# A change to a kernel

A Trainium2 kernel in Tile. Each change is traced through the code before it is run; then its result is given, and at the end why.

## The inputs

From the reference program:

~~~python
D_MODEL = 1024
BATCH = 1
SEQ = 512
DEPTH = 1
DEC_BATCH = 1
DEC_SEQ = 256
PAST_LEN = 128
N_META = 16
N_ATT_HEADS = 8
ATT_DH = 64
ATT_DV = 2 * ATT_DH
ATT_QK = N_ATT_HEADS * 2 * ATT_DH
ATT_V = N_ATT_HEADS * ATT_DV
Q_BLOCK = 128
NUM_BUCKETS = 32
MAX_DISTANCE = 128
SSM_HEADS = 16
SSM_HEADDIM = 64
SSM_INNER = SSM_HEADS * SSM_HEADDIM
SSM_GROUPS = 2
SSM_STATE = 64
SSM_CONV = 7
SSM_CONV_DIM = SSM_INNER + 2 * SSM_GROUPS * SSM_STATE
CHUNK = 128
D_MIX = ATT_V + SSM_INNER
D_IN_PROJ = 2 * ATT_QK + ATT_V + SSM_INNER + SSM_CONV_DIM + 2 * SSM_HEADS
D_FF = 2816
EPS = 1e-6
kernel_name = "hymba_diffattn_ssd_macaron_encoder"
_first_inputs = setup_inputs
_narrow_inputs = setup_inputs
~~~

The reference program's inputs, by name, type and shape:

~~~text
x_prompt: float32 [1, 512, 1024]
x_sample: float32 [1, 256, 1024]
meta_tokens: float32 [16, 1024]
ffn1_norm_w: float32 [1, 1024]
ffn1_w_gate: float32 [1, 1024, 2816]
ffn1_w_up: float32 [1, 1024, 2816]
ffn1_w_down: float32 [1, 2816, 1024]
mix_norm_w: float32 [1, 1024]
w_in: float32 [1, 1024, 5408]
rel_bias: float32 [32, 8]
lambda_q1: float32 [1, 64]
lambda_k1: float32 [1, 64]
lambda_q2: float32 [1, 64]
lambda_k2: float32 [1, 64]
attn_subln_w: float32 [1, 128]
conv_w: float32 [1, 7, 1280]
conv_b: float32 [1, 1280]
dt_bias_fwd: float32 [1, 16]
dt_bias_bwd: float32 [1, 16]
a_log_fwd: float32 [1, 16]
a_log_bwd: float32 [1, 16]
ssm_d: float32 [1, 16]
ssm_norm_w: float32 [1, 1024]
w_out: float32 [1, 2048, 1024]
ffn2_norm_w: float32 [1, 1024]
ffn2_w_gate: float32 [1, 1024, 2816]
ffn2_w_up: float32 [1, 1024, 2816]
ffn2_w_down: float32 [1, 2816, 1024]
final_norm_w: float32 [1024]
~~~

## The kernel

This version passes the check below. Parts that the changes do not touch are left out, as marked.

~~~python
import math
from contextlib import ExitStack, contextmanager
import concourse.bass as bass
import concourse.tile as tile
from concourse import mybir
from concourse.masks import make_identity
F32 = mybir.dt.float32
F32R = mybir.dt.float32r
AF = mybir.ActivationFunctionType
ALU = mybir.AluOpType
PSUM = bass.MemoryType.PSUM
P = 128
D = 1024
KD = D // P
NMETA = 16
NPR = 512
NSA = 256
T1 = NMETA + NPR + NSA
T2 = NPR + NSA
FF = 2816
KF = FF // P
EPS = 1e-6
NEGBIG = -1.0e30
NH = 8
NSH = 16
SO = NMETA + NPR + 3
XW = SO + NMETA + NSA
KTILES = [(0, 112), (112, 112), (224, 112), (336, 112), (448, 80), (528, 128), (656, 128)]
RUNS = [(-527, -91, 15), (-90, -64, 14), (-63, -46, 13), (-45, -32, 12), (-31, -23, 11), (-22, -16, 10),
# ... lines 30 to 33 left out
RLO = 527
NREL = 1040
TBW = 912
LAM_INIT = 0.8 - 0.6 * math.exp(-0.0)
SUB_SC = 2.0 ** -40
SUB_MAX = 3.4028235e38 * 2.0 ** -80
MAGIC = 0x5F3759DF
I32 = mybir.dt.int32
FILL = [[2, 2, 2, 2, 1, 1, 0, 1, 0]] * 6 + [[3, 3, 3, 3, 3, 3, 1, 1, 1]] * 2
def body(tc, x_prompt, x_sample, meta_tokens, ffn1_norm_w, ffn1_w_gate, ffn1_w_up, ffn1_w_down,
# ... lines 44 to 47 left out
    V = nc.vector
    S = nc.scalar
    G = nc.gpsimd
    top = ExitStack()
    const = top.enter_context(tc.tile_pool(name="const", bufs=1))
    wp = top.enter_context(tc.tile_pool(name="wp", bufs=1))
    up = top.enter_context(tc.tile_pool(name="up", bufs=1))
    wk = top.enter_context(tc.tile_pool(name="wk", bufs=1))
    sm = top.enter_context(tc.tile_pool(name="sm", bufs=1))
    pp = top.enter_context(tc.tile_pool(name="pp", bufs=1, space=PSUM))
    dram = top.enter_context(tc.tile_pool(name="dram", bufs=1, space=bass.MemoryType.DRAM))
    def row_u():
        return up.tile([P, T1], F32R, tag="u", name="rowu", bufs=16)
    def w4(n=1056, dt=F32):
        return wk.tile([P, 1056], dt, tag="w4", name="w4", bufs=15)[:, :n]
    def w3(n=XW + 1, dt=F32):
        return wk.tile([P, XW + 1], dt, tag="w3", name="w3", bufs=16)[:, :n]
    def small(shape, name, bufs=1):
        return sm.tile(shape, F32, tag=name, name=name, bufs=bufs)
    def ps_mm():
        return pp.tile([P, 512], F32, tag="mm", name="ps_mm", bufs=2)
    def ps_x():
        return pp.tile([P, 512], F32, tag="x", name="ps_x", bufs=2)
    def ps_s():
        return pp.tile([P, 2, 512], F32, tag="S", name="ps_s", bufs=2)
    turn = [0]
    def ps_any():
        turn[0] ^= 1
        return ps_mm() if turn[0] else ps_x()
    ident = const.tile([P, P], F32, name="ident")
    make_identity(nc, ident)
    ones = const.tile([P, P], F32, name="ones")
    V.memset(ones, 1.0)
    start = const.tile([P, 1], F32, name="start")
    S.activation(start, ones[:, 0:1], AF.Silu)
    HALF1 = [(0, T1 // 2), (T1 // 2, T1 // 2)]
    HALF2 = [(0, T2 // 2), (T2 // 2, T2 // 2)]
    REAL = [(NMETA + o, n) for o, n in HALF2]
    NPAIR = KF // 2
    BOUNDS = [0, 1, 3, 5, 7, 9, NPAIR]
    plan = []
    def plan_w8(key, src, c0, ncol=256):
        plan.extend(((key, 0), src, 0, 4, c0, ncol) if i == 0 else ((key, 4), src, 4, 4, c0, ncol) for i in range(2))
    def plan_ffn(f, wg, wu, wd):
        for g in range(len(BOUNDS) - 1):
            for i, pr in enumerate(range(BOUNDS[g], BOUNDS[g + 1])):
                plan_w8((f, "g", pr), wg, pr * 256)
                plan_w8((f, "u", pr), wu, pr * 256)
                if i == 0 and g > 0:
                    plan_down(f, wd, g - 1)
        plan_down(f, wd, len(BOUNDS) - 2)
    def plan_down(f, wd, g):
        k0, k1 = 2 * BOUNDS[g], 2 * BOUNDS[g + 1]
        for cp in range(KD // 2):
            plan.append(((f, "d", g, cp), wd, k0, k1 - k0, cp * 256, 256))
    plan_ffn(1, ffn1_w_gate[0], ffn1_w_up[0], ffn1_w_down[0])
    w_in0, w_out0 = w_in[0], w_out[0]
    plan_w8("x8", w_in0, 5120)
    W_IN_AT = {"x": 4096, "q": 0, "z": 3072}
    MIX_ORDER = [("x", 0), "dt"] + [("x", i) for i in (1, 2, 3)] + [(key, i) for key in "zq" for i in range(4)]
    for key in MIX_ORDER:
        if key == "dt":
            plan_w8("dt", w_in0, 5376, 32)
        else:
            plan_w8(key, w_in0, W_IN_AT[key[0]] + 256 * key[1])
    for pr in range(4):
        for key, at in (("v", 2048), ("k", 1024)) if pr == 0 else (("k", 1024), ("v", 2048)):
            plan_w8((key, pr), w_in0, at + 256 * pr)
    OUT_K = (8, 12, 0, 4)
    for part, k0 in enumerate(OUT_K):
        for cp in range(4):
            plan.append((("o", part, cp), w_out0, k0, 4, 256 * cp, 256))
    plan_ffn(2, ffn2_w_gate[0], ffn2_w_up[0], ffn2_w_down[0])
    def split(hi, lo, src):
        a = S.copy(hi, src)
        return a, V.tensor_tensor(lo, src, hi.bitcast(F32), ALU.subtract)
    @contextmanager
    def behind(ins):
        with ExitStack() as st:
            for i in ins:
                st.enter_context(tc.issue_after(i.ins))
            yield
    NRAW, NHL = 2, 4
    class Weights:
        raw, ready = {}, {}
        n_dma = n_split = n_got = n_free = 0
        def dma(self):
            if self.n_dma >= len(plan):
                return
            key, src, k0, nk, c0, ncol = plan[self.n_dma]
            if self.n_dma in (2, 3):
                t = w4(D).rearrange("p (k f) -> p k f", k=4)
            else:
                t = wp.tile([P, 4, 256], F32, tag="wr", name="wr", bufs=NRAW)
            nc.sync.dma_start(
                out=t[:, :nk, :ncol],
                in_=src[k0 * P:(k0 + nk) * P, c0:c0 + ncol].rearrange("(k p) f -> p k f", p=P),
            )
            self.raw[self.n_dma] = t
            self.n_dma += 1
        def split(self):
            j = self.n_split
            while self.n_dma <= j:
                self.dma()
            key, _, _, nk, _, ncol = plan[j]
            raw = self.raw.pop(j)
            hi = wp.tile([P, 4, 256], F32R, tag="wh", name="wh", bufs=NHL)
            lo = wp.tile([P, 4, 256], F32R, tag="wl", name="wl", bufs=NHL)
            ins = split(hi[:, :nk, :ncol], lo[:, :nk, :ncol], raw[:, :nk, :ncol])
            if ncol == 32:
                V.tensor_copy(hi[:, :nk, 32:64], lo[:, :nk, :32].bitcast(F32))
            self.ready[key] = [(hi[:, i, :], lo[:, i, :]) for i in range(nk)]
            self.n_split += 1
            while self.n_dma < max(self.n_split, 2) + NRAW and self.n_dma < len(plan):
                self.dma()
            return ins
        def pump(self, most=1):
            while most and self.n_split < min(len(plan), self.n_free + NHL):
                self.split()
                most -= 1
        def get(self, key):
            assert plan[self.n_got][0] == key, (plan[self.n_got][0], key)
            while self.n_split <= self.n_got:
                assert self.n_split < self.n_free + NHL
                self.split()
            self.n_got += 1
            return self.ready.pop(key)
        def get8(self, key):
            return self.get((key, 0)) + self.get((key, 4))
        def free(self, n):
            self.n_free += n
    W = Weights()
    agenda = []
    def later(gen):
        agenda.append(gen)
    def done(free=0):
        W.free(free)
        W.pump()
        for g in list(agenda):
            if next(g, None) is None:
                agenda.remove(g)
    def complete(gen):
        if gen in agenda:
            agenda.remove(gen)
            for _ in gen:
                pass
    def drain():
        while agenda:
            done()
    last_mm = [None]
    def mm3(ps, a, b, start, stop):
        (ah, al), (bh, bl) = a, b
        nc.tensor.matmul(ps, ah, bh, start=start, stop=False)
        nc.tensor.matmul(ps, al, bh, start=False, stop=False)
        last_mm[0] = nc.tensor.matmul(ps, ah, bl, start=False, stop=stop)
    def cut(pair, a, b):
        return [x[:, a:b] for x in pair]
    def dense(ps, ws, m, xs, o, n, k0=0, k1=None):
        k = len(ws)
        for i in range(k0, k if k1 is None else k1):
            mm3(ps, cut(ws[i], m * P, (m + 1) * P), cut(xs[i], o, o + n), i == 0, i == k - 1)
    def rsqrt(v, name):
        shape = list(v.shape)
        r = small(shape, name + "r", 2)
        t = small(shape, name + "t")
        V.tensor_scalar(t.bitcast(I32), v.bitcast(I32), 1, None, ALU.logical_shift_right)
        V.tensor_scalar(r.bitcast(I32), t.bitcast(I32), -1.0, float(MAGIC), ALU.mult, ALU.add)
        for _ in range(3):
            V.tensor_tensor(t, r, v, ALU.mult)
            V.scalar_tensor_tensor(t, t, -0.5, r, ALU.mult, ALU.mult)
            V.scalar_tensor_tensor(r, t, 1.5, r, ALU.add, ALU.mult)
        return r
    def diags(r, tiles):
        dg = w3()
        for i, (j, n) in enumerate(tiles):
            V.tensor_scalar(dg[:n, i * P:i * P + n], ident[:n, :n], r[:n, j:j + 1], None, ALU.mult)
        return dg
    def bcast(dst, dg, tiles):
        ps = ps_x()
        c = 0
        for i, (_, n) in enumerate(tiles):
            nc.tensor.matmul(ps[:, c:c + n], ones[:n, :], dg[:n, i * P:i * P + n], start=True, stop=True)
            c += n
        S.copy(dst[:, :c], ps[:, :c])
    def add_sq(h, m, sums):
        if m == 0:
            sums.append(w3(h.shape[-1]))
            S.activation(sums[0], h, AF.Square)
        elif m < KD - 1:
            sq = w3(h.shape[-1])
            S.activation(sq, h, AF.Square)
            G.tensor_tensor(sums[0], sums[0], sq, ALU.add)
        else:
            sums.append(w3(h.shape[-1]))
            V.tensor_tensor(sums[1], h, h, ALU.mult)
    def tok_rstd(sums, n, tn, name):
        nt = n // tn
        ps = ps_x()
        for j in range(nt):
            for i, s in enumerate(sums):
                nc.tensor.matmul(ps[:tn, j:j + 1], s[:, j * tn:(j + 1) * tn], ones[:, 0:1], start=i == 0,
                                 stop=i == len(sums) - 1)
        v = small([tn, nt], name + "v", 2)
        V.tensor_scalar(v, ps[:tn, :nt], 1.0 / D, EPS, ALU.mult, ALU.add)
        return rsqrt(v, name)
    def make_u(h, w, r_bc, c0, c1, u, ks):
        n = c1 - c0
        for k in ks:
            t = w3(n)
            V.scalar_tensor_tensor(t, h[k][:, c0:c1], w[:, k:k + 1], r_bc[:, :n], ALU.mult, ALU.mult)
            split(u[k][0][:, c0:c1], u[k][1][:, c0:c1], t)
    def new_u():
        return [(row_u(), row_u()) for _ in range(KD)]
    class Norm:
        def __init__(self, h, w, halves, tn, name):
            self.__dict__.update(h=h, w=w, halves=halves, tn=tn, name=name)
            self.u = None
            self.ss = {}
            self.chains = {}
        def after(self, m, hf):
            o, n = self.halves[hf]
            add_sq(self.h[m][:, o:o + n], m, self.ss.setdefault(hf, []))
            if m == KD - 1:
                self.chains[hf] = self.chain(o, n, self.ss[hf])
                later(self.chains[hf])
        def get(self, hf):
            for i in (range(2) if hf is None else (hf,)):
                complete(self.chains[i])
            return self.u
        def chain(self, o, n, ss):
            yield 1
            if self.u is None:
                self.u = new_u()
            tiles = [(j, self.tn) for j in range(n // self.tn)]
            r = tok_rstd(ss, n, self.tn, self.name)
            dg = diags(r, tiles)
            yield 1
            r_bc = w3(n)
            bcast(r_bc, dg, tiles)
            for k in range(0, KD, 2):
                make_u(self.h, self.w, r_bc, o, o + n, self.u, (k, k + 1))
                if k < KD - 2:
                    yield 1
    def ffn(f, h, halves, u, after, first=None, last=None, rms=None):
        g_t = {}
        def gate_up(pr):
            sg = {}
            w = {}
            parts = (first or halves) if pr == 0 else halves
            end = len(parts) - 1
            def unit(which, m, i):
                o, n = parts[i]
                if which not in w:
# ... lines 301 to 325 left out
            else:
                for which in range(2):
                    for m in range(2):
                        for i in range(len(parts)):
                            unit(which, m, i)
        def d_unit(ws, k0, m, part):
            o, n = part
            ps = ps_any()
            dense(ps[:, :n], ws, m % 2, [g_t[k0 + i] for i in range(len(ws))], o, n)
            dst = h[m][:, o:o + n]
            V.scalar_tensor_tensor(dst, ps[:, :n], 0.5, dst, ALU.mult, ALU.add)
        def down(g):
            k0 = 2 * BOUNDS[g]
            if g < len(BOUNDS) - 2:
                for cp in range(KD // 2):
                    ws = W.get((f, "d", g, cp))
                    for m in (2 * cp, 2 * cp + 1):
                        for i, part in enumerate(halves):
                            d_unit(ws, k0, m, part)
                            done(1 if m % 2 and i else 0)
            else:
                ws = {}
                parts = last or halves
                for i, part in enumerate(parts):
                    for m in range(KD):
                        if m % 2 == 0 and i == 0:
                            ws[m // 2] = W.get((f, "d", g, m // 2))
                        d_unit(ws[m // 2], k0, m, part)
                        after(m, i)
                        done(1 if m % 2 and i == len(parts) - 1 else 0)
        ng = len(BOUNDS) - 1
        for g in range(ng):
            for i, pr in enumerate(range(BOUNDS[g], BOUNDS[g + 1])):
                gate_up(pr)
                if i == 0 and g > 0:
                    down(g - 1)
        down(ng - 1)
    h_d = dram.tile([KD, P, T2], F32, name="h_d")
    fv_d = dram.tile([NH, NREL], F32, name="fv_d")
    fr_d = dram.tile([NH, P, NREL], F32, name="fr_d")
    h1 = [w3(T1) for _ in range(KD)]
    toks = [(meta_tokens, NMETA, 0)]
    toks += [(x_prompt[0, i * P:(i + 1) * P, :], P, NMETA + i * P) for i in range(NPR // P)]
    toks += [(x_sample[0, i * P:(i + 1) * P, :], P, NMETA + NPR + i * P) for i in range(NSA // P)]
    prm1 = small([8, P], "prm1")
    S.dma_start(out=prm1, in_=ffn1_norm_w[0].rearrange("(k p) -> k p", p=P))
    xt = []
    def load_x(i):
        src, n, c = toks[i]
        t = w4(D)
        nc.sync.dma_start(out=t[:n], in_=src)
        xt.append(t)
# ... lines 378 to 384 left out
    n1w = const.tile([P, 8], F32, name="n1w")
    u1 = new_u()
    rms1 = w3(T1)
    PARTS = [(0, NMETA + 2 * P), (NMETA + 2 * P, 2 * P), (NMETA + 4 * P, 2 * P)]
    def put(j, c, n):
        hi, lo = cut(u1[j], c, c + n)
        src = h1[j][:, c:c + n]
        a = S.activation(hi, src, AF.Copy, scale=n1w[:, j:j + 1])
        return a, V.scalar_tensor_tensor(lo, src, n1w[:, j:j + 1], hi.bitcast(F32), ALU.mult, ALU.subtract)
    def put_h(eng, j, ps, c, n):
        if eng:
            return S.copy(h1[j][:, c:c + n], ps)
        return V.tensor_copy(h1[j][:, c:c + n], ps)
    def flip(ps, j, i):
        n = toks[i][1]
        nc.tensor.transpose(ps, xt[i][:n, j * P:(j + 1) * P], ident[:n, :n])
    def squares(tiles):
        ss = small([P, 4], "xss", 2)[:, :len(tiles)]
        V.memset(ss, 1.0)
        junk = w4(D)
        for a, i in enumerate(tiles):
            n = toks[i][1]
            ins = S.activation(junk[:n], xt[i][:n], AF.Square, accum_out=ss[:n, a:a + 1])
            yield ss, ins
    def first_norm(tiles, ss):
        n = len(tiles)
        v = small([P, 4], "xv", 2)[:, :n]
        V.tensor_scalar(v, ss, 1.0 / D, EPS, ALU.mult, ALU.add)
        at = [(a, toks[i][1]) for a, i in enumerate(tiles)]
        dg = diags(rsqrt(v, "xr"), at)
        yield 1
        bcast(rms1[:, toks[tiles[0]][2]:], dg, at)
        yield 1
    def take_x(b, ins):
        i0 = 2 * b + 1
        c = toks[i0][2]
# ... lines 421 to 439 left out
    ps = ps_s()[:, 0, :]
# ... lines 441 to 443 left out
    sq = squares([0, 1, 2])
    next(sq)
    ss, a = next(sq)
    for js in ((0, 1, 2), (3, 4, 5), (6, 7)):
        ps = (ps_x if js[0] == 3 else ps_mm)()
        at = [ps[:, C0 * i:C0 * i + C0] for i in range(len(js))]
# ... lines 450 to 458 left out
        _, a = next(sq)
    with behind([a]):
        a, _ = W.split()
    ins = [a, ins]
    for js in (range(4), range(4, 8)):
        ps = ps_x() if js[0] else ps_s()[:, 0, :]
# ... lines 465 to 469 left out
    chain = first_norm([0, 1, 2], ss)
# ... lines 471 to 485 left out
    for src, n in rows:
# ... lines 487 to 490 left out
    prmT = const.tile([P, P], F32, name="prmT")
    mixw, n2w, finw, ssmw, cbw = (prmT[:, a:a + n] for a, (_, n) in zip(offs, rows))
    subw = const.tile([P, 1], F32, name="subw")
    dvec = const.tile([P, 8], F32, name="dvec")
    dtb = const.tile([P, 32], F32, name="dtb")
    nega = const.tile([P, 32], F32, name="nega")
    lam2 = const.tile([P, 2], F32, name="lam2")
    neglam = const.tile([P, 1], F32, name="neglam")
    def parameters():
        def rep(dst, src, n):
            nc.sync.dma_start(out=dst, in_=src.partition_broadcast(n))
        for _ in range(30):
            yield 1
        V.memset(prm, 0.0)
        for (src, n), a in zip(rows, offs):
# ... lines 506 to 517 left out
        for i, src in enumerate((lambda_q1, lambda_k1, lambda_q2, lambda_k2)):
            rep(lqk[:, i, :], src[0], P)
        for _ in range(4):
            yield 1
        ps = ps_x()
# ... lines 523 to 531 left out
        for lo, hi, b in RUNS:
# ... lines 533 to 542 left out
    def u_first(i):
        if i:
            complete(takes[i])
            if i == 1:
                later(takes[2])
        return u1
    nm = Norm(h1, mixw, HALF1, 98, "nm")
    ffn(1, h1, HALF1, u_first, nm.after, first=PARTS, rms=rms1)
    def um(hf=None):
        return nm.get(hf)
    z_d = dram.tile([KD, P, T2], F32, name="z_d")
    q_d = dram.tile([NH, P, T2], F32, name="q_d")
    yg_d = dram.tile([KD, P, T2], F32, name="yg_d")
    att_d = dram.tile([NH, P, T2], F32, name="att_d")
    ar_d = dram.tile([2, NSH, T2], F32, name="ar_d")
    CH = [NMETA + P * c if c < 4 else SO + NMETA + P * (c - 4) for c in range(6)]
    tris = w3()
    def tri(i, step, base, fill_in=1.0, fill_out=0.0):
        t = tris[:, i * P:(i + 1) * P]
        G.memset(t, fill_in)
        G.affine_select(out=t, in_=t, compare_op=ALU.is_ge, fill=fill_out, base=base,
                        pattern=[[step, P]], channel_multiplier=-step)
        return t
# ... lines 566 to 571 left out
    sel = const.tile([64, 32], F32, name="sel")
    for j in range(2):
        V.tensor_copy(sel[32 * j:32 * j + 32, :], ident[32 * j:32 * j + 32, 32 * j:32 * j + 32])
    HT = T1 // 2
    E0 = NMETA + NPR - HT
    pads = {}
    def dt_unit(ws):
        for o, n in HALF1:
            ps = ps_any()
            for k in range(KD):
                uh, ul = cut(um()[k], o, o + n)
                if k:
                    nc.tensor.matmul(ps[0:32, :n], ws[k][0][:, 0:32], ul, start=False, stop=False)
                nc.tensor.matmul(ps[0:64, :n], ws[k][0][:, 0:64], uh, start=k == 0, stop=k == KD - 1)
                if not k:
                    nc.tensor.matmul(ps[0:32, :n], ws[k][0][:, 0:32], ul, start=False, stop=False)
            S.copy(dt2[0:64, o:o + n], ps[0:64, :n])
        done(2)
# ... lines 590 to 597 left out
        ps = ps_any()
# ... lines 599 to 606 left out
    def conv(t):
        pad = pads.pop(t)
        acc = w4(XW)
        S.activation(acc, pad[:, 0:XW], AF.Identity, bias=cbw[:, t:t + 1], scale=prmT[:, cw0 + t:cw0 + t + 1])
        for j in range(1, 7):
            cw = cw0 + 10 * j + t
            V.scalar_tensor_tensor(acc, pad[:, j:j + XW], prmT[:, cw:cw + 1], acc, ALU.mult, ALU.add)
            if j % 3 == 0:
                yield 1
        xbc[t] = w4(XW + 1) if t >= 8 else w3()
        S.activation(xbc[t][:, :XW], acc, AF.Silu)
    w8 = W.get8("x8"), W.get8(("x", 0))
    for hf in range(2):
# ... lines 620 to 625 left out
    def exps():
        S.activation(nega, nega, AF.Exp)
        V.tensor_scalar(nega, nega, -1.0, None, ALU.mult)
        S.activation(lam2, lam2, AF.Exp)
        V.tensor_tensor(neglam, lam2[:, 1:2], lam2[:, 0:1], ALU.subtract)
        V.tensor_scalar(neglam, neglam, -LAM_INIT, None, ALU.add)
    def ssm_prep():
        rows3 = [w3() for _ in range(3)]
        def part(i, a, c):
            return rows3[i][:, a:a + 32 * c].rearrange("p (c h) -> p c h", h=32)
        dt, a, b = part(0, 0, 7), part(0, 224, 7), part(0, 448, 7)
        c_, lnd, asp = part(1, 0, 7), part(1, 224, 7), part(1, 448, 6)
        dec, cd = part(2, 0, 7), part(2, 224, 6)
        ps = ps_x()
# ... lines 640 to 675 left out
        ps = ps_x()
# ... lines 677 to 693 left out
    def tok_X(col, n):
        X = w4(D)
        ps = ps_s()
        for m in range(8):
            nc.tensor.transpose(ps[:n, m // 4, (m % 4) * P:(m % 4 + 1) * P], xbc[m][:, col:col + n], ident)
        S.copy(X[:n, :].rearrange("p (b f) -> p b f", b=2), ps[:n])
        return X
    def tok_B(col, n):
        B = small([P, P], "B", 4)
        ps = ps_x()
        nc.tensor.transpose(ps[:n, :P], xbc[8][:, col:col + n], ident)
        S.copy(B[:n], ps[:n, :P])
        return B
    def decayed(X, n, dcol, d):
        xd = w4(D)
        V.tensor_tensor(xd[:n, :].rearrange("p (h e) -> p h e", h=16), X[:n, :].rearrange("p (h e) -> p h e", h=16),
                        ssm["dec"][:n, dcol, 16 * d:16 * d + 16].unsqueeze(2).to_broadcast([n, 16, 64]), ALU.mult)
        return xd
    def states(args):
        ps = ps_s()
        for g in range(2):
            for d, (xd, B, n) in enumerate(args):
                nc.tensor.matmul(ps[64 * d:64 * d + 64, g, :], B[:n, 64 * g:64 * g + 64], xd[:n, g * 512:(g + 1) * 512],
                                 start=True, stop=True)
        return ps
    def seq(chunks, meta_col):
        L = len(chunks)
        H = [w4(D).rearrange("p (g f) -> p g f", g=2) for _ in range(L)]
        cur = w4(D).rearrange("p (g f) -> p g f", g=2)
        fw, bw = slice(0, 64), slice(64, P)
        X, B = tok_X(meta_col, NMETA), tok_B(meta_col, NMETA)
        yield 1
        ps = states([(decayed(X, NMETA, 6, 0), B, NMETA)])
# ... lines 727 to 749 left out
        def load_ab(c, g):
            ab = []
            for d in range(2):
                t = w4(D).rearrange("p (h t) -> p h t", h=8)
                nc.sync.dma_start(out=t, in_=ar_d[d, 8 * g:8 * g + 8, P * c:P * c + P].partition_broadcast(P))
                ab.append(t)
            ea = w4(D).rearrange("p (h t) -> p h t", h=8)
            for d in range(2):
                nc.sync.dma_start(out=ea[64 * d:64 * d + 64],
                                  in_=ar_d[d, 8 * g:8 * g + 8, P * c:P * c + P].partition_broadcast(64))
            ab_q.append((ab, ea))
        for i, c in enumerate(chunks):
            col = CH[c]
            kk = 128 if i < L - 1 else 64
            X = Xs[c]
# ... lines 765 to 818 left out
    vt = {}
    def v_units(pr):
        ws = W.get8(("v", pr))
        vs = [[w4(D, F32R).rearrange("p (j f) -> p j f", j=4) for _ in range(2)] for _ in range(2)]
# ... lines 823 to 836 left out
    SEQ = [(NMETA, 0, NPR), (SO + NMETA, NPR, NSA)]
    def gate(q):
        a, o, n = SEQ[q]
        ss = ssm["ss", q] = w4(n)
        zs = []
        def load(t):
            z = w4(n)
            nc.sync.dma_start(out=z, in_=z_d[t][:, o:o + n])
            zs.append(z)
# ... lines 846 to 856 left out
    def gated():
        r2_bc = w4(T2)
        for q, (a, o, n) in enumerate(SEQ):
            r = tok_rstd([ssm["ss", q]], n, P, "n2")
            yield 1
            tiles = [(j, P) for j in range(n // P)]
            bcast(r2_bc[:, o:], diags(r, tiles), tiles)
            for t in range(KD):
                y = xbc[t][:, a:a + n]
                V.scalar_tensor_tensor(y, y, ssmw[:, t:t + 1], r2_bc[:, o:o + n], ALU.mult, ALU.mult)
                nc.sync.dma_start(out=yg_d[t][:, o:o + n], in_=y)
                yield 1
    def both(a, b):
        a, b = [a], [b]
        while a or b:
            for g in (a, b):
                if g and next(g[0], None) is None:
                    g.pop()
            yield 1
    side = ssd_side()
    acc = [0.0]
    PACE = {"x": 2, "q": 2, "z": 2, "v": 1, "k": 2}
    def steps(kind):
        acc[0] += PACE[kind]
        while acc[0] >= 1:
            acc[0] -= 1
            next(side, None)
    for key in MIX_ORDER[2:]:
        kind, pr = key
        ws = W.get8(key)
# ... lines 887 to 903 left out
    for _ in v_units(0):
        steps("v")
    kt = {}
    NK = T1 + NMETA
    NS = NMETA + NPR
    def k_units(pr):
        ws = W.get8(("k", pr))
        for m in range(2):
            kh = [w3(NK, F32R) for _ in range(2)]
            kt[2 * pr + m] = kh
            for hf, (o, n) in enumerate(HALF1):
# ... lines 915 to 927 left out
                if hf == 0:
                    for c in range(2):
                        V.tensor_copy(kh[c][:, NS:NS + NMETA], kh[c][:, 0:NMETA].bitcast(F32))
                done(2 if m and hf else 0)
                yield 1
    h2 = {}
    nf = Norm([None] * KD, n2w, HALF2, P, "nf")
    xo = {}
    raws = {}
    att_sb = {}
    def load_y(k):
        if k < KD and k not in raws:
            raws[k] = w4(T2)
            nc.sync.dma_start(out=raws[k], in_=yg_d[k])
    def prep_y(k):
        load_y(k)
        load_y(k + 1)
        pair = xo[8 + k] = [row_u()[:, :T2] for _ in range(2)]
        split(*pair, raws.pop(k))
    def prep_att(hd):
        if hd in att_sb:
            raw = att_sb.pop(hd)
        else:
            raw = w4(T2)
            nc.sync.dma_start(out=raw, in_=att_d[hd])
        pair = xo[hd] = [row_u()[:, :T2] for _ in range(2)]
        ps = ps_s()
        for q in range(6):
            nc.tensor.transpose(ps[:, q // 3, (q % 3) * P:(q % 3 + 1) * P], raw[:, q * P:(q + 1) * P], ident)
        hi, lo = (x.rearrange("p (b t) -> p b t", b=2) for x in pair)
        S.activation(hi, ps[:, :, :384], AF.Copy, scale=subw[:, 0:1])
        V.scalar_tensor_tensor(lo, ps[:, :, :384], subw[:, 0:1], hi.bitcast(F32), ALU.mult, ALU.subtract)
    def o_unit(ws, part, m, hf, free):
        if m not in h2:
            h2[m] = nf.h[m] = w3(T2)
            nc.sync.dma_start(out=h2[m], in_=h_d[m])
        o, n = HALF2[hf]
        ps = ps_mm() if part < 3 else ps_any()
        k0 = OUT_K[part]
        dense(ps[:, :n], ws, m % 2, [xo[k0 + k] for k in range(4)], o, n)
        dst = h2[m][:, o:o + n]
# ... lines 969 to 971 left out
        done(free)
    def out_units(part):
        for cp in range(KD // 2):
            ws = W.get(("o", part, cp))
# ... lines 976 to 985 left out
    def fill():
        yield from k_units(0)
        for pr in range(1, 4):
            yield from k_units(pr)
            yield from v_units(pr)
        for k in range(4):
            prep_y(k)
        for part in range(3):
            yield from out_units(part)
    filler = fill()
    def unit(n=1):
        for _ in range(n):
            next(filler, None)
    def scores(tb, qh, kh, i, c):
        nk = NS if i < 4 else NMETA + NSA
        nb, w = (2, nk // 2) if i < 4 else (1, nk)
        k0 = 0 if i < 4 else NS
        ps = ps_s()
        for b in range(nb):
            for part in range(2):
                nc.tensor.matmul(ps[:, b, :w], qh[c][part][:, P * i:P * i + P],
                                 kh[c][:, k0 + b * w:k0 + b * w + w], start=part == 0, stop=part == 1)
        return ps
    def softmax_a(tb, qh, kh, i, A, s0s):
        nk = NS if i < 4 else NMETA + NSA
        nb, w = (2, nk // 2) if i < 4 else (1, nk)
# ... lines 1012 to 1018 left out
        dst = A[i]
# ... lines 1020 to 1035 left out
        tb = tb_t[hd] = w4(TBW)
        src = fr_d[hd]
# ... lines 1038 to 1048 left out
        ps = ps_s()
        ss = small([P, 6], "oss", 2)
# ... lines 1051 to 1073 left out
    for _ in range(8):
        unit()
        steps("k")
    for _ in side:
# ... lines 1078 to 1080 left out
    for hd in range(NH):
        pr, hm = divmod(hd, 2)
        A = []
# ... lines 1084 to 1100 left out
        for (q0, nq, tiles) in ((0, 4, [(c, n, j) for j, (c, n) in enumerate(KTILES[:5])]),
# ... lines 1102 to 1104 left out
            def pv_mm(t):
                c, n, j = tiles[t]
                mm3(pv[:, :nq * P], [x[:n, hm * P:(hm + 1) * P] for x in vt[pr][j]],
                    [x[:n, :nq * P] for x in ahls[t]], t == 0, t == len(tiles) - 1)
# ... lines 1109 to 1119 left out
            pv_mm(len(tiles) - 1)
            S.copy(o[:, q0 * P:(q0 + nq) * P], pv[:, :nq * P])
        pend = (hd, o, s0s)
    subnorm(*pend)
    for _ in filler:
        pass
    prep_att(NH - 1)
    ws = {}
    for hf in range(2):
        for m in range(KD):
            if m % 2 == 0 and hf == 0:
                ws[m // 2] = W.get(("o", 3, m // 2))
            o_unit(ws[m // 2], 3, m, hf, m % 2 and hf)
    h2l = [h2[m] for m in range(KD)]
    ssf = {}
    LAST = [(0, NPR), (NPR, NSA)]
    def final(m, hf):
        o, n = LAST[hf]
        hs = h2l[m][:, o:o + n]
        add_sq(hs, m, ssf.setdefault(hf, []))
        S.activation(hs, hs, AF.Identity, scale=finw[:, m:m + 1])
        if m == KD - 1:
            later(finish(hf))
    def finish(hf):
        o, n = LAST[hf]
        for _ in range(1 if hf else 3):
            yield 1
        r = tok_rstd(ssf[hf], n, P, "no")
        for q in range(n // P):
            j = o // P + q
            ob = w4(D)
            if hf:
                pss = (ps_s()[:, 0, :], ps_s()[:, 0, :]) if q == 0 else (ps_mm(), ps_x())
            else:
                both_b = ps_s()
                pss = both_b[:, 0, :], both_b[:, 1, :]
            for k in range(KD):
                nc.tensor.transpose(pss[k // 4][:, k % 4 * P:k % 4 * P + P], h2l[k][:, j * P:(j + 1) * P], ident)
            if hf:
                V.tensor_scalar(ob[:, 512:], pss[1], r[:, q:q + 1], None, ALU.mult)
                S.activation(ob[:, :512], pss[0], AF.Copy, scale=r[:, q:q + 1])
            elif q % 2:
                V.tensor_scalar(ob.rearrange("p (b f) -> p b f", b=2), both_b, r[:, q:q + 1], None, ALU.mult)
            else:
                S.activation(ob.rearrange("p (b f) -> p b f", b=2), both_b, AF.Copy, scale=r[:, q:q + 1])
            dst = y_prompt[0, j * P:(j + 1) * P, :] if j < 4 else y_sample[0, (j - 4) * P:(j - 3) * P, :]
            nc.sync.dma_start(out=dst, in_=ob)
            yield 1
    ffn(2, h2l, HALF2, nf.get, final, last=LAST)
    drain()
    top.close()
_INS = ['x_prompt', 'x_sample', 'meta_tokens', 'ffn1_norm_w', 'ffn1_w_gate', 'ffn1_w_up', 'ffn1_w_down',
        'mix_norm_w', 'w_in', 'rel_bias', 'lambda_q1', 'lambda_k1', 'lambda_q2', 'lambda_k2', 'attn_subln_w',
        'conv_w', 'conv_b', 'dt_bias_fwd', 'dt_bias_bwd', 'a_log_fwd', 'a_log_bwd', 'ssm_d', 'ssm_norm_w',
        'w_out', 'ffn2_norm_w', 'ffn2_w_gate', 'ffn2_w_up', 'ffn2_w_down', 'final_norm_w']
_OUTS = [((1, 512, 1024), 'float32'), ((1, 256, 1024), 'float32')]
def kernel(**inputs):
# ... lines 1177 to 1181 left out
    for name in _INS:
        a = _np.ascontiguousarray(inputs[name])
        arrays[f"in_{name}_dram"] = a
        args.append(nc.dram_tensor(f"in_{name}_dram", a.shape, mybir.dt.from_np(a.dtype), kind="ExternalInput").ap())
    for i, (shape, dtype) in enumerate(_OUTS):
        dt = mybir.dt.from_np(_np.dtype(dtype))
        args.append(nc.dram_tensor(f"out_{i}_dram", shape, dt, kind="ExternalOutput").ap())
# ... lines 1189 to 1193 left out
~~~

## The check

Each version is built for the chip and then run in the instruction-level simulator with its race detector on. The run must end, and the outputs must be finite and agree with the reference within bounds. A version can fail by a data race, a semaphore race, a deadlock, NaN or inf, wrong values, a read of memory that it has not written, or a refusal by the build. The simulator fills memory that was never written with NaN and refuses most reads of bytes that still belong to an earlier tile. Tile gives a tile its slot at its first write; tiles of one tag take their slots in the order in which the code first writes them, while other ready work may be reordered; a deadlock over slots is found when the kernel is built.

## Change 1, to the kernel above

~~~diff
--- before.py
+++ after.py
@@ -51,17 +51,28 @@
     top = ExitStack()
     const = top.enter_context(tc.tile_pool(name="const", bufs=1))
     wp = top.enter_context(tc.tile_pool(name="wp", bufs=1))
-    up = top.enter_context(tc.tile_pool(name="up", bufs=1))
+    sm = top.enter_context(tc.tile_pool(name="sm", bufs=1))
     wk = top.enter_context(tc.tile_pool(name="wk", bufs=1))
-    sm = top.enter_context(tc.tile_pool(name="sm", bufs=1))
     pp = top.enter_context(tc.tile_pool(name="pp", bufs=1, space=PSUM))
     dram = top.enter_context(tc.tile_pool(name="dram", bufs=1, space=bass.MemoryType.DRAM))
+    def w3(n=XW + 1, dt=F32):
+        return wk.tile([P, XW + 1], dt, tag="w3", name="w3", bufs=32)[:, :n]
     def row_u():
-        return up.tile([P, T1], F32R, tag="u", name="rowu", bufs=16)
+        return w3(T1, F32R)
+    stretch = []
+    def next_stretch(name):
+        if stretch:
+            stretch.pop().close()
+        st = ExitStack()
+        pool = st.enter_context(tc.tile_pool(name=name, bufs=1, reuse_waits="tile"))
+        stretch.append(st)
+        stretch_pool[0] = pool
+    stretch_pool = [None]
+    next_stretch("mix")
     def w4(n=1056, dt=F32):
-        return wk.tile([P, 1056], dt, tag="w4", name="w4", bufs=15)[:, :n]
-    def w3(n=XW + 1, dt=F32):
-        return wk.tile([P, XW + 1], dt, tag="w3", name="w3", bufs=16)[:, :n]
+        return stretch_pool[0].tile([P, 1056], dt, tag="w4", name="w4", bufs=15)[:, :n]
+    def f3(n, dt=F32):
+        return stretch_pool[0].tile([P, XW + 1], dt, tag="f3", name="f3", bufs=18)[:, :n]
     def small(shape, name, bufs=1):
         return sm.tile(shape, F32, tag=name, name=name, bufs=bufs)
     def ps_mm():
@@ -85,9 +96,25 @@
     REAL = [(NMETA + o, n) for o, n in HALF2]
     NPAIR = KF // 2
     BOUNDS = [0, 1, 3, 5, 7, 9, NPAIR]
-    plan = []
+    raws_in = []
+    jobs = []
+    def plan_1(key, src, k0, nk, c0, ncol):
+        jobs.append((key, "1", (len(raws_in),)))
+        raws_in.append((src, k0, nk, c0, ncol))
     def plan_w8(key, src, c0, ncol=256):
-        plan.extend(((key, 0), src, 0, 4, c0, ncol) if i == 0 else ((key, 4), src, 4, 4, c0, ncol) for i in range(2))
+        for k0 in (0, 4):
+            plan_1((key, k0), src, k0, 4, c0, ncol)
+    def plan_fast(key, src, c0):
+        a = len(raws_in)
+        for kind, r in (("a", (a,)), ("b", (a, a + 1)), ("c", (a + 1,)), ("d", (a, a + 1))):
+            jobs.append(((key, kind), kind, r))
+        raws_in.extend((src, k0, 4, c0, 256) for k0 in (0, 4))
+    def plan_ffn_fast(f, wg, wu, wd):
+        for g in range(len(BOUNDS) - 1):
+            for pr in range(BOUNDS[g], BOUNDS[g + 1]):
+                for key, src in (("g", wg), ("u", wu)):
+                    (plan_fast if pr else plan_w8)((f, key, pr), src, pr * 256)
+            plan_down(f, wd, g)
     def plan_ffn(f, wg, wu, wd):
         for g in range(len(BOUNDS) - 1):
             for i, pr in enumerate(range(BOUNDS[g], BOUNDS[g + 1])):
@@ -99,7 +126,7 @@
     def plan_down(f, wd, g):
         k0, k1 = 2 * BOUNDS[g], 2 * BOUNDS[g + 1]
         for cp in range(KD // 2):
-            plan.append(((f, "d", g, cp), wd, k0, k1 - k0, cp * 256, 256))
+            plan_1((f, "d", g, cp), wd, k0, k1 - k0, cp * 256, 256)
     plan_ffn(1, ffn1_w_gate[0], ffn1_w_up[0], ffn1_w_down[0])
     w_in0, w_out0 = w_in[0], w_out[0]
     plan_w8("x8", w_in0, 5120)
@@ -116,8 +143,8 @@
     OUT_K = (8, 12, 0, 4)
     for part, k0 in enumerate(OUT_K):
         for cp in range(4):
-            plan.append((("o", part, cp), w_out0, k0, 4, 256 * cp, 256))
-    plan_ffn(2, ffn2_w_gate[0], ffn2_w_up[0], ffn2_w_down[0])
+            plan_1(("o", part, cp), w_out0, k0, 4, 256 * cp, 256)
+    plan_ffn_fast(2, ffn2_w_gate[0], ffn2_w_up[0], ffn2_w_down[0])
     def split(hi, lo, src):
         a = S.copy(hi, src)
         return a, V.tensor_tensor(lo, src, hi.bitcast(F32), ALU.subtract)
@@ -128,13 +155,14 @@
                 st.enter_context(tc.issue_after(i.ins))
             yield
     NRAW, NHL = 2, 4
+    last_use = {r: j for j, (_, _, rs) in enumerate(jobs) for r in rs}
     class Weights:
         raw, ready = {}, {}
-        n_dma = n_split = n_got = n_free = 0
+        n_dma = n_split = n_got = n_free = n_used = 0
         def dma(self):
-            if self.n_dma >= len(plan):
+            if self.n_dma >= len(raws_in):
                 return
-            key, src, k0, nk, c0, ncol = plan[self.n_dma]
+            src, k0, nk, c0, ncol = raws_in[self.n_dma]
             if self.n_dma in (2, 3):
                 t = w4(D).rearrange("p (k f) -> p k f", k=4)
             else:
@@ -147,26 +175,56 @@
             self.n_dma += 1
         def split(self):
             j = self.n_split
-            while self.n_dma <= j:
+            key, kind, rs = jobs[j]
+            while self.n_dma <= max(rs):
                 self.dma()
-            key, _, _, nk, _, ncol = plan[j]
-            raw = self.raw.pop(j)
+            raw = [self.raw[r] for r in rs]
             hi = wp.tile([P, 4, 256], F32R, tag="wh", name="wh", bufs=NHL)
             lo = wp.tile([P, 4, 256], F32R, tag="wl", name="wl", bufs=NHL)
-            ins = split(hi[:, :nk, :ncol], lo[:, :nk, :ncol], raw[:, :nk, :ncol])
-            if ncol == 32:
-                V.tensor_copy(hi[:, :nk, 32:64], lo[:, :nk, :32].bitcast(F32))
-            self.ready[key] = [(hi[:, i, :], lo[:, i, :]) for i in range(nk)]
+            if kind == "1":
+                _, _, nk, _, ncol = raws_in[rs[0]]
+                ins = split(hi[:, :nk, :ncol], lo[:, :nk, :ncol], raw[0][:, :nk, :ncol])
+                if ncol == 32:
+                    V.tensor_copy(hi[:, :nk, 32:64], lo[:, :nk, :32].bitcast(F32))
+                self.ready[key] = [(hi[:, i, :], lo[:, i, :]) for i in range(nk)]
+            else:
+                ins = self.split_fast(key, kind, raw, hi, lo)
+            for r in rs:
+                if last_use[r] == j:
+                    del self.raw[r]
+                    self.n_used += 1
             self.n_split += 1
-            while self.n_dma < max(self.n_split, 2) + NRAW and self.n_dma < len(plan):
+            while self.n_dma < max(self.n_used, 2) + NRAW and self.n_dma < len(raws_in):
                 self.dma()
             return ins
+        def split_fast(self, key, kind, raw, hi, lo):
+            x, y = slice(0, P), slice(P, 2 * P)
+            if kind == "c":
+                ins = split(hi, lo, raw[0])
+                self.ready[key] = [[(hi[:, i, c], lo[:, i, c]) for i in range(4)] for c in (x, y)]
+                return ins
+            hv, lv = (t.rearrange("p a b -> p (a b)").rearrange("p (s k f) -> p s k f", s=2, k=4) for t in (hi, lo))
+            if kind == "a":
+                ins = split(hv[:, 0], lv[:, 0], raw[0][:, :, x])
+            else:
+                sums = stretch_pool[0].tile([P, 2 * 4 * P], F32, tag="sums", name="sums", bufs=1)
+                t = sums.rearrange("p (s k f) -> p s k f", s=2, k=4)
+                if kind == "b":
+                    V.tensor_tensor(t[:, 1], raw[0][:, :, y], raw[1][:, :, y], ALU.add)
+                    V.tensor_tensor(t[:, 0], t[:, 1], raw[0][:, :, x], ALU.add)
+                else:
+                    V.tensor_tensor(t[:, 0], raw[0][:, :, x], raw[0][:, :, y], ALU.add)
+                    V.tensor_tensor(t[:, 1], raw[1][:, :, x], raw[1][:, :, y], ALU.add)
+                    V.tensor_tensor(t[:, 1], t[:, 0], t[:, 1], ALU.add)
+                ins = split(hv, lv, t)
+            self.ready[key] = [[(hv[:, q, i], lv[:, q, i]) for i in range(4)] for q in range(1 if kind == "a" else 2)]
+            return ins
         def pump(self, most=1):
-            while most and self.n_split < min(len(plan), self.n_free + NHL):
+            while most and self.n_split < min(len(jobs), self.n_free + NHL):
                 self.split()
                 most -= 1
         def get(self, key):
-            assert plan[self.n_got][0] == key, (plan[self.n_got][0], key)
+            assert jobs[self.n_got][0] == key, (jobs[self.n_got][0], key)
             while self.n_split <= self.n_got:
                 assert self.n_split < self.n_free + NHL
                 self.split()
@@ -229,16 +287,16 @@
             nc.tensor.matmul(ps[:, c:c + n], ones[:n, :], dg[:n, i * P:i * P + n], start=True, stop=True)
             c += n
         S.copy(dst[:, :c], ps[:, :c])
-    def add_sq(h, m, sums):
+    def add_sq(h, m, sums, new=w3):
         if m == 0:
-            sums.append(w3(h.shape[-1]))
+            sums.append(new(h.shape[-1]))
             S.activation(sums[0], h, AF.Square)
         elif m < KD - 1:
-            sq = w3(h.shape[-1])
+            sq = new(h.shape[-1])
             S.activation(sq, h, AF.Square)
             G.tensor_tensor(sums[0], sums[0], sq, ALU.add)
         else:
-            sums.append(w3(h.shape[-1]))
+            sums.append(new(h.shape[-1]))
             V.tensor_tensor(sums[1], h, h, ALU.mult)
     def tok_rstd(sums, n, tn, name):
         nt = n // tn
@@ -360,6 +418,206 @@
                 if i == 0 and g > 0:
                     down(g - 1)
         down(ng - 1)
+    class FastNorm(Norm):
+        def chain(self, o, n, ss):
+            hf = int(o > 0)
+            yield 1
+            if not hf:
+                self.B = [[], []]
+                self.rb = w3(2 * n)
+                self.T = {}
+            u = self.B[hf]
+            pairs = []
+            tiles = [(j, self.tn) for j in range(n // self.tn)]
+            r = tok_rstd(ss, n, self.tn, self.name)
+            dg = diags(r, tiles)
+            yield 1
+            r_bc = self.rb[:, o:o + n]
+            bcast(r_bc, dg, tiles)
+            def two(t):
+                return t[:, :n], t[:, n:2 * n]
+            def normed(dst, k, c):
+                V.scalar_tensor_tensor(dst, self.h[k][:, c:c + n], self.w[:, k:k + 1], self.rb[:, c:c + n],
+                                       ALU.mult, ALU.mult)
+            def halves_of(hi, lo, t):
+                S.copy(hi, t)
+                V.tensor_tensor(lo, t, hi.bitcast(F32), ALU.subtract)
+            for k in range(KD):
+                hi, lo = two(row_u())
+                if hf:
+                    if k < 4:
+                        pairs.append([f3(2 * n), None])
+                    else:
+                        pairs[k - 4][1] = f3(2 * n)
+                    t = pairs[k % 4][k // 4][:, n:]
+                else:
+                    t = w3(n)
+                normed(t, k, o)
+                halves_of(hi, lo, t)
+                u.append((hi, lo))
+                if k % 2:
+                    yield 1
+            if not hf:
+                return
+            for k in range(4):
+                for i in range(2):
+                    normed(pairs[k][i][:, :n], k + 4 * i, 0)
+            yield 1
+            for k in range(4):
+                (t11, t12), (t21, t22) = (two(x) for x in pairs[k])
+                V.tensor_tensor(t12, t11, t12, ALU.subtract)
+                V.tensor_tensor(t22, t22, t12, ALU.add)
+                V.tensor_tensor(t11, t11, t22, ALU.subtract)
+                V.tensor_tensor(t21, t21, t22, ALU.subtract)
+                for i, (key, t) in enumerate((("t2", t22), ("n1", t12), ("m3", t11), ("m4", t21))):
+                    pair = two(f3(2 * n, F32R))
+                    halves_of(*pair, t)
+                    self.T.setdefault(key, []).append(pair)
+                    if i == 1:
+                        yield 1
+                yield 1
+    def ffn_fast(f, h, halves, norm, after, last):
+        g_t = {}
+        (o0, n0), (o1, n1) = halves
+        sg = {}
+        def split_g(m, o, n):
+            if m not in g_t:
+                g_t[m] = [w3(T2, F32R), w3(T2, F32R)]
+            split(*cut(g_t[m], o, o + n), sg[m][:, o:o + n])
+        def first():
+            ws = {}
+            for i, (o, n) in enumerate(halves):
+                for which in range(2):
+                    if not i:
+                        ws[which] = W.get8((f, "gu"[which], 0))
+                    for m in range(2):
+                        ps = ps_any()
+                        norm.get(i)
+                        dense(ps[:, :n], ws[which], m, norm.B[i], 0, n)
+                        if not i and not which:
+                            sg[m] = w3(T2)
+                        t = sg[m][:, o:o + n]
+                        if which == 0:
+                            S.activation(t, ps[:, :n], AF.Silu)
+                        else:
+                            V.tensor_tensor(t, ps[:, :n], t, ALU.mult)
+                            split_g(m, o, n)
+                        done(2 if i and m else 0)
+        def quad(which, pr):
+            m0, m1 = 2 * pr, 2 * pr + 1
+            st = {}
+            B, T = norm.B, norm.T
+            def prod(ps, n, ws, us, go_on=False):
+                for i in range(4):
+                    mm3(ps[:, :n], ws[i], cut(us[i], 0, n), i == 0 and not go_on, i == 3)
+            def out(m, hf):
+                o, n = halves[hf]
+                t = at[m, hf]
+                if which == 0:
+                    S.activation(t, t, AF.Silu)
+                else:
+                    s = sg[m][:, o:o + n]
+                    V.tensor_tensor(s, s, t, ALU.mult)
+                    split_g(m, o, n)
+            def wget(kind):
+                st[kind] = W.get(((f, "gu"[which], pr), kind))
+            at = {}
+            def p1():
+                wget("a")
+                if which == 0:
+                    for m in (m0, m1):
+                        sg[m] = w3(T2)
+                        for hf, (o, n) in enumerate(halves):
+                            at[m, hf] = sg[m][:, o:o + n]
+                else:
+                    ta, tb = f3(n0 + max(n0, n1)), f3(n1)
+                    at[m0, 0], at[m0, 1], at[m1, 0], at[m1, 1] = ta[:, :n0], ta[:, :n1], ta[:, n0:2 * n0], tb
+                S2 = ps_s()
+                st["x"], st["y"] = S2[:, 0], S2[:, 1]
+                prod(st["x"], n0, st["a"][0], B[0][:4])
+                S.copy(at[m0, 0], st["x"][:, :n0])
+                done(1)
+            def p6():
+                wget("b")
+                prod(st["y"], n0, st["b"][0], T["t2"])
+                V.tensor_tensor(at[m1, 0], at[m0, 0], st["y"][:, :n0], ALU.subtract)
+                done()
+            def p5():
+                st["z"] = ps_mm()
+                prod(st["z"], n1, st["b"][1], T["n1"])
+                V.tensor_tensor(at[m1, 1], st["z"][:, :n1], at[m1, 0][:, :n1], ALU.add)
+                done(1)
+            def p2():
+                wget("c")
+                prod(st["x"], n0, st["c"][0], B[0][4:], True)
+                if which == 0:
+                    S.activation(at[m0, 0], st["x"][:, :n0], AF.Silu)
+                else:
+                    s = sg[m0][:, o0:o0 + n0]
+                    V.tensor_tensor(s, st["x"][:, :n0], s, ALU.mult)
+                    split_g(m0, o0, n0)
+                done()
+            def p7():
+                wget("d")
+                st["q"] = ps_x()
+                prod(st["q"], n0, st["d"][0], T["m3"])
+                V.tensor_tensor(at[m1, 1], st["q"][:, :n1], at[m1, 1], ALU.subtract)
+                out(m1, 1)
+                done()
+            def p3():
+                prod(st["z"], n1, st["d"][1], B[1][4:], True)
+                V.tensor_tensor(at[m0, 1], st["z"][:, :n1], at[m1, 0][:, :n1], ALU.add)
+                out(m0, 1)
+                done(1)
+            def p4():
+                prod(st["q"], n0, st["c"][1], T["m4"], True)
+                V.tensor_tensor(at[m1, 0], st["q"][:, :n0], at[m1, 0], ALU.subtract)
+                out(m1, 0)
+                done(1)
+            return [p1, p6, p5, p2, p7, p3, p4]
+        def d_unit(ws, k0, m, part):
+            o, n = part
+            ps = ps_any()
+            dense(ps[:, :n], ws, m % 2, [g_t[k0 + i] for i in range(len(ws))], o, n)
+            dst = h[m][:, o:o + n]
+            V.scalar_tensor_tensor(dst, ps[:, :n], 0.5, dst, ALU.mult, ALU.add)
+        def down(g):
+            k0 = 2 * BOUNDS[g]
+            if g < len(BOUNDS) - 2:
+                for cp in range(KD // 2):
+                    ws = W.get((f, "d", g, cp))
+                    for i in (1, 0) if g else (0, 1):
+                        for m in (2 * cp, 2 * cp + 1):
+                            d_unit(ws, k0, m, halves[i])
+                            done(1 if m % 2 and i == (0 if g else 1) else 0)
+            else:
+                ws = {}
+                for i, part in enumerate(last):
+                    for m in range(KD):
+                        if m % 2 == 0 and i == 0:
+                            ws[m // 2] = W.get((f, "d", g, m // 2))
+                        d_unit(ws[m // 2], k0, m, part)
+                        after(m, i)
+                        done(1 if m % 2 and i == len(last) - 1 else 0)
+        first()
+        norm.get(None)
+        down(0)
+        norm.B[1][:4] = [None] * 4
+        for g in range(1, len(BOUNDS) - 1):
+            late = None
+            for pr in range(BOUNDS[g], BOUNDS[g + 1]):
+                for which in range(2):
+                    steps = quad(which, pr)
+                    steps[0]()
+                    if late:
+                        late()
+                    for step in steps[1:6]:
+                        step()
+                    late = steps[6]
+            late()
+            if g == len(BOUNDS) - 2:
+                next_stretch("end")
+            down(g)
     h_d = dram.tile([KD, P, T2], F32, name="h_d")
     fv_d = dram.tile([NH, NREL], F32, name="fv_d")
     fr_d = dram.tile([NH, P, NREL], F32, name="fr_d")
@@ -931,7 +1189,7 @@
                 done(2 if m and hf else 0)
                 yield 1
     h2 = {}
-    nf = Norm([None] * KD, n2w, HALF2, P, "nf")
+    nf = FastNorm([None] * KD, n2w, HALF2, P, "nf")
     xo = {}
     raws = {}
     att_sb = {}
@@ -1124,6 +1382,7 @@
     for _ in filler:
         pass
     prep_att(NH - 1)
+    next_stretch("ffn2")
     ws = {}
     for hf in range(2):
         for m in range(KD):
@@ -1136,7 +1395,7 @@
     def final(m, hf):
         o, n = LAST[hf]
         hs = h2l[m][:, o:o + n]
-        add_sq(hs, m, ssf.setdefault(hf, []))
+        add_sq(hs, m, ssf.setdefault(hf, []), w4)
         S.activation(hs, hs, AF.Identity, scale=finw[:, m:m + 1])
         if m == KD - 1:
             later(finish(hf))
@@ -1165,8 +1424,9 @@
             dst = y_prompt[0, j * P:(j + 1) * P, :] if j < 4 else y_sample[0, (j - 4) * P:(j - 3) * P, :]
             nc.sync.dma_start(out=dst, in_=ob)
             yield 1
-    ffn(2, h2l, HALF2, nf.get, final, last=LAST)
+    ffn_fast(2, h2l, HALF2, nf, final, LAST)
     drain()
+    stretch.pop().close()
     top.close()
 _INS = ['x_prompt', 'x_sample', 'meta_tokens', 'ffn1_norm_w', 'ffn1_w_gate', 'ffn1_w_up', 'ffn1_w_down',
         'mix_norm_w', 'w_in', 'rel_bias', 'lambda_q1', 'lambda_k1', 'lambda_q2', 'lambda_k2', 'attn_subln_w',
~~~

### Trace

1. Hunks in order.
 - Pools: `up` goes, `sm` moves ahead of `wk`, `w3` gets 32 slots, and `row_u` becomes `w3(T1, F32R)`. `w4`, `f3` (18 slots) and `sums` come from a stretch pool.
 - Planning: `plan` becomes `jobs` plus `raws_in`, with `plan_fast` and `plan_ffn_fast`.
 - `Weights`: `n_used`, `last_use` and `split_fast` are new.
 - `add_sq` takes `new`.
 - `FastNorm` and `ffn_fast` are added.
 - `nf` becomes `FastNorm`. `next_stretch("ffn2")` comes after `prep_att(NH - 1)`, and "end" before the last `down`.
 - `final` uses `w4`, and the last stretch is closed.

2. Algebra of the seven products. Let A11, A12 be the x columns of raw 0 and 1, and A21, A22 the y columns. The chain gives n1 = B11-B12, t2 = B22+n1, m3 = B11-t2 = B12-B22, m4 = B21-t2. Job "b" gives [A11+A21+A22, A21+A22]. Job "d" gives [A11+A21, sum of all four].
 - After `p6`, at[m1,0] = A11·B11 - (A11+A21+A22)·t2.
 - `p5` makes at[m1,1] = -(A21+A22)·B22 + A11(B12-B22).
 - `p7` subtracts that from (A11+A21)·m3, giving A21·B12+A22·B22. Correct.
 - `p3` gives A11·B12+A12·B22, and `p4` gives A21·B11+A22·B21. Both are correct.

3. Does the alias `at[m0, 0]` and `at[m0, 1]` on `ta` destroy a live value? `p1` writes it and `p6` reads it. With `which` 1, `p2` reads PSUM rather than `at`, and `p3` then overwrites a dead value. `at[m1, 0]` sits at `ta[:, n0:2 * n0]`, columns 384 to 767, within 804.

4. PSUM resumption: `p7` reads `st["q"]`, then `p4` continues with `start=False`. The Trainium skill's PSUM page says a later matmul without `first_mm` adds where the bit is set, that `last_mm` has no effect, and that a synchronised mid-group read is allowed. x and y are separate banks of one `ps_s`; z is `ps_mm` and q is `ps_x`. No other group starts in those banks while they are held. The next `p1` takes the second `ps_s` slot, so the late `p4` is not blocked.

5. Weight slots, first fast quad: jobs a, b, c, d fill four slots. `p1` frees a, `p5` frees b, `p3` frees d while c is still needed by `p4`. Seven jobs may then be split with three dead, so four are live, which matches NHL. If the seventh split did wait on c, `p4`'s matmuls need only q, m4 and c, none of which waits on that split. Raw tiles: `n_dma < max(self.n_used, 2) + NRAW` keeps two alive, both held until "d", where `last_use` releases them. Loads 2 and 3 still take `w4`.

6. Job order: g0, u0, four downs, then per pair g(a,b,c,d), u(a,b,c,d), with `plan_down` after each group. `first()`, `down(0)`, the quads and `down(g)` ask in the same order, so the assert holds. `down(g)` frees on its last half (i = 1 for g = 0, i = 0 later).

7. `w3` occupancy. Merging two 16-slot tags cannot exceed 32 in the old stages. In `first()` the peak is h 8, rows 16, `rb` 1, `sg` 2, `g_t` 4: 31. Later groups hold h 8, rows 12, `g_t` 8, `sg` 2: 30. At a change of pair it is 20+4+1+2 = 27. Slots suffice.

8. `f3` occupancy: before pass k, 8-2k inputs and 4k outputs are live, and four more outputs are added. k = 0 gives 12, k = 1 gives 14, k = 3 gives 2+16 = 18, the exact bound. In a quad, 16 operands plus `ta`, `tb` make 18, and the late `p4` of an up quad overlaps only a gate `p1`, which takes no `f3`.

9. Who writes `rb` before chain 1 recomputes half 0? Chain 0 writes `rb[:, :384]`. It has eight `done` calls before chain 1 is created, more than its six yields. `norm.get(None)` precedes `down(0)`, so `h` is still unmodified. Rows of width 768 fit in T1 = 784.

10. Stretch changes: visible `w4` readers from "mix" finish before "ffn2". In "ffn2" the printed code takes only `f3` and `sums`; in "end" only `w4`. The hidden lines of `o_unit` are not guessed at. After the last `late()`, only down jobs remain, so no `sums` tile is taken in "end".

11. Space, since the total looks near the limit. Slots are padded to 32 bytes.
 - `w3`: 804·4 = 3216, padded 3232, times 32 = 103424. Before: 16·3232 + 16·3136 = 101888. Growth is 1536.
 - `wp`: `wr` 2·4096, `wh` and `wl` 4·4096 each: 40960.
 - "mix": 15·4224 = 63360. "ffn2": 18·3232 + 4096 = 62272, smaller. The maximum is 63360.
 - Sum so far: 207744.

12. Printed constants: `ident`, `ones`, `prmT` 1536; six narrow ones 192; `dtb`, `nega` 256; `sel` 128. That is 2112, total 209856. Printed `sm`: B 4·512 = 2048 and `prm1` 512, giving 212416. The norm temporaries of nm, n2, nf and no take 160 each, 640; `xss`, `xv`, `xrr`, `xrt` take 224; `oss` takes 64. That is 928, total 213344.

13. The Trainium skill's SBUF page gives about 208 KiB usable, 224 less 16 of descriptor scratch: 212992 bytes. The new printed total exceeds it by 352 bytes. The old total, 211808, fits with 1184 to spare, so it agrees with the passing kernel, and the growth of 1536 is larger than that room. Hidden small tiles could only add. Hidden lines of `kernel` might alter the scratch; they are left out.

14. Weighing: algebra, slot counts, weight order and PSUM reuse all close. The remaining fault is the SBUF total of steps 11 to 13, met at build before any instruction runs. Its weak point is how exact the 208 KiB limit is. The forecast is a refusal for lack of space, with considerable doubt.

Verdict before the run: the build refuses it (chance of passing: 48 in 100).

### Result

The version was refused by the build.

~~~text
ValueError: Not enough space for pool "mix" with 61.875 kb per partition, max_allocated=0 in MemoryType.SB. There was 60.6875 kb per partition left
  Pool allocated at kernel.py:67
  line 1450, in kernel: body(tc, *args)
  line 1430, in body: top.close()
~~~

## Trying a fix

Step 13 found this space fault. Pool "mix" needs 61.875 kb, step 11's 63360 bytes; 60.6875 kb, 62144 bytes, remain. The shortage is 1216 bytes. "ffn2" at 62272 would also miss, by 128. The repair returns the 1536 bytes of `row_u` widening, within the same 32 slots.

~~~diff
--- before.py
+++ after.py
@@ -57,7 +57,7 @@
     dram = top.enter_context(tc.tile_pool(name="dram", bufs=1, space=bass.MemoryType.DRAM))
     def w3(n=XW + 1, dt=F32):
-        return wk.tile([P, XW + 1], dt, tag="w3", name="w3", bufs=32)[:, :n]
+        return wk.tile([P, XW + 1], dt, tag="w3", name="w3", bufs=16)[:, :n]
     def row_u():
-        return w3(T1, F32R)
+        return wk.tile([P, T1], F32R, tag="u", name="rowu", bufs=16)
     stretch = []
     def next_stretch(name):
@@ -483,5 +483,5 @@
         def split_g(m, o, n):
             if m not in g_t:
-                g_t[m] = [w3(T2, F32R), w3(T2, F32R)]
+                g_t[m] = [w3(T2, F32R), row_u() if m > 1 else w3(T2, F32R)]
             split(*cut(g_t[m], o, o + n), sg[m][:, o:o + n])
         def first():
~~~

The space left becomes 63680 bytes, enough for 63360 and 62272. The new risk is a slot deadlock. In `first()`, tag "u" holds 16 rows and "w3" holds h 8, `rb`, `sg` 2, `g_t` 4: 15. Later "u" holds 12 rows and 4 low parts, exactly 16, and "w3" 14. Earlier stages regain their old 16 and 16. A hidden fault in the untested fast path, or in `f3` at its exact 18, remains the larger doubt. Chance of passing: 77 in 100.

The patched version stopped with an error in the simulator.

~~~text
RuntimeError: I-13274: start=False matmul into ps_s_13222 outside an open accumulation group in that PSUM bank (none started, already stopped, or the data belongs to another group): missing start=True?
~~~

### A second try, on top of the first

The space refusal is gone; a fault it hid now shows. The message names a `start=False` matmul into a `ps_s` tile with no open group in its bank. In the printed fast path only `st["x"]` resumes such a tile: `p1` ends its group by `i == 3`, and `p2` continues with `go_on` true. Step 4 took the stopped group as resumable; the check does not. `p3` and `p4` resume `st["z"]` and `st["q"]` likewise. A repair needs every product in its own group and the sums formed outside. Leaving the groups open would rest on the simulator accepting reads of them. Instead `p2` reuses x after its copy, `p3` the dead y, `p4` the dead x, and vector adds join the products.

~~~diff
--- before.py
+++ after.py
@@ -508,7 +508,7 @@
             st = {}
             B, T = norm.B, norm.T
-            def prod(ps, n, ws, us, go_on=False):
+            def prod(ps, n, ws, us):
                 for i in range(4):
-                    mm3(ps[:, :n], ws[i], cut(us[i], 0, n), i == 0 and not go_on, i == 3)
+                    mm3(ps[:, :n], ws[i], cut(us[i], 0, n), i == 0, i == 3)
             def out(m, hf):
                 o, n = halves[hf]
@@ -550,11 +550,7 @@
             def p2():
                 wget("c")
-                prod(st["x"], n0, st["c"][0], B[0][4:], True)
-                if which == 0:
-                    S.activation(at[m0, 0], st["x"][:, :n0], AF.Silu)
-                else:
-                    s = sg[m0][:, o0:o0 + n0]
-                    V.tensor_tensor(s, st["x"][:, :n0], s, ALU.mult)
-                    split_g(m0, o0, n0)
+                prod(st["x"], n0, st["c"][0], B[0][4:])
+                V.tensor_tensor(at[m0, 0], st["x"][:, :n0], at[m0, 0], ALU.add)
+                out(m0, 0)
                 done()
             def p7():
@@ -566,11 +562,13 @@
                 done()
             def p3():
-                prod(st["z"], n1, st["d"][1], B[1][4:], True)
+                prod(st["y"], n1, st["d"][1], B[1][4:])
                 V.tensor_tensor(at[m0, 1], st["z"][:, :n1], at[m1, 0][:, :n1], ALU.add)
+                V.tensor_tensor(at[m0, 1], st["y"][:, :n1], at[m0, 1], ALU.add)
                 out(m0, 1)
                 done(1)
             def p4():
-                prod(st["q"], n0, st["c"][1], T["m4"], True)
+                prod(st["x"], n0, st["c"][1], T["m4"])
                 V.tensor_tensor(at[m1, 0], st["q"][:, :n0], at[m1, 0], ALU.subtract)
+                V.tensor_tensor(at[m1, 0], st["x"][:, :n0], at[m1, 0], ALU.add)
                 out(m1, 0)
                 done(1)
~~~

Every product now starts and stops its own group, so the refused form is gone from the fast path. No tile is added: the late `p4` holds one `ps_s` slot while the next `p1` takes the other. `at[m0, 0]` stays live until `p2`, before `p3` overwrites its alias. Each vector add has one PSUM input. The build has accepted the slots, so the remaining doubt is mostly the values and any later simulator refusal. Chance of passing: 86 in 100.

The patched version passed the check.

The run confirms that the pools fit, that the split tags cause no deadlock, and that separately closed groups give values within bounds; the patched version was not run on a chip. It cures both refusals for the check. It gives up the shared `w3` tag and the accumulation in PSUM across `p2`, `p3` and `p4`, for three more vector adds a quad. "A repair needs every product in its own group" is not shown: open groups were not tried.

## Why change 1 failed

The deciding rule is that a pool must fit in what the pools around it leave; it comes from the message, and the sizes come from the code. Before the change, rows had their own tag of `T1` = 784 floats, 3136 bytes a slot. Those narrower slots saved 16·96 = 1536 bytes and kept 320 to spare.

The second fault has another rule, which comes from the simulator's message: under the simulator's check of accumulation groups, a `start=False` matmul needs an open accumulation group in its bank. A `stop` ends the group for that check. Before the change, the printed `dense` passed `stop` only at the last `i`, so no group was resumed there. By the Trainium skill's PSUM page, `last_mm` changes nothing on the chip and a matmul without `first_mm` adds where the bit is set, so here only the checker objects; the patch cures that fault for the check.

On a chip. The build refuses this version, so no program exists and nothing reaches a chip.

The trace in hindsight. The forecast was right. Steps 11 to 13 decided it; the growth of 1536 and the 63360 bytes of "mix" recount exactly.

Step 13's 1184 bytes to spare and its excess of 352 bytes count printed tiles only; by the build's message the spare was 320 and the excess is 1216. Against the skill's 212992, itself approximate, the gap is 864 bytes, likely mostly tiles in left-out lines.

Step 14's doubt over the exact limit did not change the outcome. Step 14 is false for the check where it says that PSUM reuse closes and that the SBUF total is the remaining fault: the resumed groups were a second one. Step 6 is false in "i = 0 later" for the last group, whose `down` frees its weights at `i == len(last) - 1`, which is 1; the order of the jobs is not touched by this. Step 4 closed the resumed PSUM groups by the skill page alone, which speaks for the chip, and left the checker's view open; the first try's run showed that the checker refuses them. Step 2's algebra agrees with the passing values, though the patched version sums the products elsewhere. Step 7 counted its peak in one merged tag; the patched version splits the tag. Step 10 leaves aside the left-out lines of `o_unit`.

To carry over. When two tags of different widths are merged into one, multiply the padded width difference by the slots moved and hold it against the room left for the last pool, counting left-out small tiles as extra. Ask of each resumed accumulation what the checker allows after `stop`, as well as what the chip does.
